# A change to a kernel

A Trainium2 kernel in raw Bass. Each change is traced through the code before it is run; then its result is given, and at the end why.

## The inputs

From the reference program:

~~~python
D_MODEL = 1024
BATCH = 1
SEQ = 256
DEPTH = 2
CHUNK = 64
D_CONV = D_MODEL // 4
CONV_WIDTH = 31
SB_HEAD_DIM = 64
D_SB = D_MODEL // 2
N_SB_HEADS = D_SB // SB_HEAD_DIM
RET_HEAD_DIM = 64
D_RET = D_MODEL // 4
N_RET_HEADS = D_RET // RET_HEAD_DIM
D_MIX = D_CONV + D_SB + D_RET
D_IN_PROJ = 2 * D_CONV + 3 * D_SB + 4 * D_RET
D_FF = ((8 * D_MODEL // 3 + 127) // 128) * 128
Q_BLOCK = 128
ROPE_BASE = 10000.0
EPS = 1e-6
GRID_W = 64
CTX_LEN = 256
N_HEADS = 8
Q_LORA = 384
KV_LORA = 256
QK_NOPE = 64
QK_ROPE = 32
V_HEAD = 64
ATTN_SCALE = (QK_NOPE + QK_ROPE) ** -0.5
HY_WIDTH = 512
HY_EMB = 17
HY_FILTER_HIDDEN = 64
HY_DECAY_MIN = -math.log(1e-2) / 1.5
HY_DECAY_MAX = -math.log(1e-2) / 0.3
D_FF_2 = 2816
N_EXPERTS = 8
TOP_K = 2
N_DENSE = (DEPTH + 1) // 2
N_MOE = DEPTH // 2
KV_START = Q_LORA
HY_START = KV_START + KV_LORA + QK_ROPE
GATE_START = HY_START + 3 * HY_WIDTH
IN_COLS = GATE_START + 2 * D_MODEL
_drawn_inputs = setup_inputs
def setup_inputs(seed=0):
    out = dict(first_inputs(seed))
    for name, value in second_inputs(seed + 1).items():
        if name != "x":
            out[name + "_2"] = value
    return out
def setup_inputs(seed=0):
    import zlib
    import numpy as np
    out = dict(_drawn_inputs(seed))
    spreads = {}
    factors = {'ffn1_norm': 2.791,
     'conv_ln_g': 4.416,
     'conv_ln_b': 5.982,
     'ret_norm_g': 5.092,
     'ffn2_norm': 4.08,
     'ctx_2': 3.856,
     'norm1_g_2': 3.638,
     'norm2_g_2': 4.852,
     'q_norm_g_2': 8.0,
     'kv_norm_g_2': 8.0,
     'w_uk_2': 2.801,
     'hy_short_b_2': 4.221,
     'hy_b1_2': 8.0,
     'hy_b2_2': 5.566,
     'hy_freq_2': 8.0,
     'hy_decay_2': 4.145,
     'final_g_2': 2.843}
    for name, (base, spread) in spreads.items():
        noise = np.random.default_rng([zlib.crc32(name.encode()), seed]).standard_normal(out[name].shape)
        drawn = base * np.exp(spread * noise) if base else spread * noise
        out[name] = __import__('jax').numpy.asarray(drawn.astype(out[name].dtype))
    for name, factor in factors.items():
        out[name] = (out[name] * factor).astype(out[name].dtype)
    return out
~~~

## The kernel

This version passes the check below. Parts that the changes do not touch are left out, as marked.

~~~python
from contextlib import ExitStack
import math
import concourse.bass as bass
from concourse import mybir
import numpy as np
F32 = mybir.dt.float32
F32R = mybir.dt.float32r
ALU = mybir.AluOpType
ACT = mybir.ActivationFunctionType
AX = mybir.AxisListType
T = 256
D = 1024
KT = D // 128
FF = 2816
NF = FF // 128
HALF = T // 2
EPS = 1e-6
CONV_W = 31
IN2 = 4256
# ... lines 20 to 25 stand in the diff
OFF = FFU
SCALE = (64 + 32) ** -0.5
TOP_K = 2
ROUND = 1.5 * 2.0 ** 23
TWO_PI_HI = 6.28125
# ... lines 31 to 42 stand in the diff
    for f in range(NF):
        out += [("gate", f), ("up", f)]
        if f >= 1:
            out.append(("down", f - 1))
    return out + [("down", NF - 1)]
FFN = ffn_order()
FFN_AT = {x: n for n, x in enumerate(FFN)}
class Heard:
# ... lines 51 to 54 left out
    def next(self, k):
        self.seen[k] += 1
        return self.base[k] + self.seen[k]
    def enter(self, loop, reg):
        per = PER[(self.name, loop)]
        self.keep = (dict(self.seen), dict(self.base))
        for k in self.seen:
            if per.get(k, 0):
                self.base[k] = self.base[k] + self.seen[k] + reg * per[k]
                self.seen[k] = 0
        self.start = dict(self.seen)
    def leave(self, loop, trips):
        per = PER[(self.name, loop)]
        seen, base = self.keep
        got = {k: self.seen[k] - self.start[k] for k in seen if self.seen[k] != self.start[k]}
        assert got == {k: v for k, v in per.items() if v}, (self.name, loop, got)
        for k in seen:
            self.seen[k] = seen[k] + trips * per.get(k, 0)
            self.base[k] = base[k]
def program(nc, A, out):
    with ExitStack() as ctx:
        def sb(name, shape, dt=F32):
            return ctx.enter_context(nc.sbuf_tensor(name, shape, dt))
        def sem(name):
            return ctx.enter_context(nc.semaphore(name))
        raw = sb("raw", [128, RAW, 1024])
        split_at = nc.sbuf_base
        whi = sb("whi", [128, SPLIT, 1024], F32R)
        wlo = sb("wlo", [128, SPLIT, 1024], F32R)
        S = nc.alloc_sbuf_tensor_at("scratch", [128, 2 * SPLIT * 1024], F32, offset=split_at)
        X = sb("X", [128, KT, T])
        C = sb("C", [128, KT, T])
        Hhi = sb("Hhi", [128, KT, T], F32R)
        Hlo = sb("Hlo", [128, KT, T], F32R)
        TT = sb("TT", [128, KT, T])
        Ghi = sb("Ghi", [128, KT, T], F32R)
        Glo = sb("Glo", [128, KT, T], F32R)
        m_at = nc.sbuf_base
        M = sb("M", [128, 42 * 256])
        sg = nc.alloc_sbuf_tensor_at("sg", [128, 2, T], F32, offset=m_at)
# ... lines 95 to 102 stand in the diff
        blk = sb("blk", [128, 128])
        perm64 = sb("perm64", [128, 128])
        perm96 = sb("perm96", [96, 96])
        selk = sb("selk", [128, 2, 96])
        mask = sb("mask", [128, 384])
# ... lines 108 to 113 left out
        MOD = sb("MOD", [128, 2, 48, 2])
        GS = sb("GS", [128, 2, 2, 2, KT])
        R = sb("R", [128, T])
        rt = sb("rt", [128, KT, NE])
        earlier = sb("earlier", [128, NE, NE])
# ... lines 119 to 137 left out
        ACC = ctx.enter_context(nc.psum_tensor("ACC", [128, KT, T], F32))
        W = ctx.enter_context(nc.psum_tensor("W", [128, 4, 512], F32))
        hs = {n: sem(n) for n in ("pe_to_act", "pe_to_dve", "act_to_pe", "act_to_dve", "dve_to_pe",
                                  "dve_to_act", "act_done", "dve_done", "dve_to_pool", "act_to_pool")}
        pe_to_act, pe_to_dve, act_to_pe, act_to_dve, dve_to_pe, dve_to_act, act_done, dve_done = (
# ... lines 143 to 145 left out
        landed = [sem(f"landed{s}") for s in range(RAW)]
        weight_high = sem("weight_high")
        weight_split = sem("weight_split")
        weight_used = sem("weight_used")
        plain_used = sem("plain_used")
# ... lines 151 to 156 stand in the diff
        def ffn_units(wg, wu, u0, wd):
            us = []
            for kind, f in FFN:
                if kind == "down":
                    us.append((wd[f * 128:(f + 1) * 128, :].rearrange("p (k n) -> p k n", k=KT), KT, 128))
                else:
                    us.append(cols(wg if kind == "gate" else wu, (u0 if kind == "up" else 0) + f * 128, 128))
            return us
# ... lines 165 to 168 left out
        KV_UNITS = [384, 512, 544]
        def in2_units(l, full):
            w = A["w_in_2"][l]
            at = ([0, 128, 256] if full else []) + KV_UNITS + ([HY0 + 128 * i for i in range(12)] if full else [])
# ... lines 173 to 186 left out
        class Place:
            def __init__(self, u, land):
                self.u, self.land = u, land
            def after(self, n, split=True):
                return Place(self.u + n if split else self.u, [x + len(range(s, n, RAW)) for s, x in enumerate(self.land)])
# ... lines 192 to 198 left out
        def places1(l):
            p = Place(layers.u + l * one.u, [x + l * y for x, y in zip(layers.land, one.land)])
            got = {}
# ... lines 202 to 207 left out
        at = Place(layers.u + 2 * one.u, [x + 2 * y for x, y in zip(layers.land, one.land)])
        for inst, l, full in MIXES:
            phases = [("ffx", FFU), ("ffc", FFU)] if inst == "c1" else []
            phases += [(inst + "in", 18 if full else 3), (inst + "qkv", 16 if full else 8)]
            phases += [(inst + "merge", 32), (inst + "out", KT)] if full else []
            for name, n in phases:
# ... lines 214 to 222 stand in the diff
                for n, (src, kt, nn) in enumerate(units):
                    s = n % RAW
                    if n >= RAW:
                        sp.wait_ge(weight_split, OFF + p.u + n - RAW + 1)
                    else:
                        j = (before - 1) - ((before - 1 - s) % RAW)
                        sp.wait_ge(weight_split, OFF + p.u - before + max(j, 0) + 1)
                    sp.dma_start(raw[:, s, 0:kt * nn].rearrange("p (k n) -> p k n", k=kt), src).then_inc(landed[s], 16)
            for n in range(MODU):
                src, kt, nn = cols(A["w_mod_2"][n // 48], n % 48 * 128, 128)
                if n >= RAW:
                    sp.wait_ge(plain_used, n - RAW + 1)
                sp.dma_start(raw[:, n % RAW, :].rearrange("p (k n) -> p k n", k=kt), src).then_inc(landed[n % RAW], 16)
            sp.wait_ge(plain_used, MODU)
# ... lines 237 to 245 left out
            before = FFU
            def phase(name, units):
# ... lines 248 to 250 left out
                before = len(units)
            for inst, l, full in MIXES:
                if inst == "c1":
                    for nm in ("ffx", "ffc"):
                        phase(nm, ffn_units(A["ffn_w_gate_2"][0], A["ffn_w_up_2"][0], 0, A["ffn_w_down_2"][0]))
                phase(inst + "in", in2_units(l, full))
                phase(inst + "qkv", qkv_units(l, full))
                if full:
# ... lines 259 to 274 stand in the diff
            heard = Heard("pool", hs)
            n_const = 0
            def const(dst, src):
                nonlocal n_const
                pool.dma_start(dst, src).then_inc(consts_in, 16)
# ... lines 280 to 286 left out
            def row(t, r0, v):
# ... lines 288 to 291 left out
            for l in range(2):
                at = 0
                for k in ("ffn1_norm", "mix_norm", "ffn2_norm", "conv_b", "conv_ln_g", "conv_ln_b", "ret_norm_g"):
                    at = row(l, at, vec(A[k][l]))
                at = row(l, at, A["conv_w"][l].rearrange("w (a b) -> (w a) b", b=128))
                assert at == 94
                row(2, 48 * l, vec(A["b_mod_2"][l]))
            at = 0
            for k in ("norm1_g_2", "norm2_g_2", "q_norm_g_2", "kv_norm_g_2", "hy_short_b_2", "hy_bias_2"):
                for l in range(2):
                    at = row(3, at, vec(A[k][l]))
# ... lines 303 to 340 left out
        ZT = S[:, 9984:11008].rearrange("p (a n) -> p a n", a=2)
        YF = S[:, 7936:9984].rearrange("p (f n) -> p f n", f=4)
        TMP = S[:, 11008:12032].rearrange("p (a n) -> p a n", a=2)
# ... lines 344 to 350 stand in the diff
        MERGE = [(KT, 128), (KT, 128), (4, 128), (4, 128)] * KT
        to_in1 = lambda n: "act"
        to_in2 = lambda full: lambda n: "act" if n < (6 if full else 3) else "dve"
        to_merge = lambda n: "act" if n % 4 < 2 else "dve"
        @block.tensor
        def _(pe):
            heard = Heard("pe", hs)
            mm = nc.tensor.matmul
            def f32(o, a, b, start=True, stop=True):
                return mm(o, a, b, start=start, stop=stop, skip_group_check=True)
            def mm3(o, wh, wl, xh, xl, start, stop, swap=False):
                for i, (a, b) in enumerate(((wh, xh), (wh, xl), (wl, xh))):
                    if swap:
                        a, b = b, a
                    last = mm(o, a, b, start=start and i == 0, stop=stop and i == 2, skip_group_check=True)
                return last
            def linear(p, units, x, to, token_major=()):
                N = len(units)
                for n, (kt, nn) in enumerate(units):
                    pe.wait_ge(weight_split, OFF + p.u + n + 1)
                    if n >= 4:
                        pe.wait_ge(hs[to(n - 4) + "_to_pe"], heard.next(to(n - 4) + "_to_pe"))
                    sl = n % SPLIT
                    xh, xl = x(n)
                    parts = [slice(0, T)] if n not in token_major else [slice(0, 128), slice(128, T)]
                    for ts in parts:
                        for k in range(kt):
                            w_h, w_l = whi[:, sl, k * nn:(k + 1) * nn], wlo[:, sl, k * nn:(k + 1) * nn]
                            o = W[0:nn, n % 4, 0:T] if len(parts) == 1 else W[:, n % 4, ts]
                            last = mm3(o, w_h, w_l, xh[:, k, ts], xl[:, k, ts], k == 0, k == kt - 1, swap=len(parts) > 1)
                    last.then_inc(weight_used, 1)
                for n in range(max(N - 4, 0), N):
                    pe.wait_ge(hs[to(n) + "_to_pe"], heard.next(to(n) + "_to_pe"))
            def norm(kt=KT):
                pe.wait_ge(act_to_pe, heard.next("act_to_pe"))
# ... lines 386 to 388 left out
            def ffn(p):
                pe.wait_ge(dve_to_pe, heard.next("dve_to_pe"))
                for n, (kind, f) in enumerate(FFN):
                    pe.wait_ge(weight_split, OFF + p.u + n + 1)
                    sl = n % SPLIT
                    if kind == "down":
                        pe.wait_ge(dve_to_pe, heard.next("dve_to_pe"))
                        for d in range(KT):
                            wh, wl = whi[:, sl, d * 128:(d + 1) * 128], wlo[:, sl, d * 128:(d + 1) * 128]
                            last = mm3(ACC[:, d, :], wh, wl, hhi[:, f % 2, :], hlo[:, f % 2, :],
                                       f == 0 and d % 2 == 0, f == NF - 1)
                    else:
                        o = W[:, f % 4, 0:T] if kind == "gate" else W[:, f % 4, T:2 * T]
                        for k in range(KT):
                            last = mm3(o, whi[:, sl, k * 128:(k + 1) * 128], wlo[:, sl, k * 128:(k + 1) * 128],
                                       Hhi[:, k, :], Hlo[:, k, :], k == 0, k == KT - 1)
                    last.then_inc(weight_used, 1)
# ... lines 406 to 477 left out
            def hyena():
# ... lines 479 to 512 left out
                last.then_inc(pe_to_dve, 1)
# ... lines 514 to 517 left out
                last.then_inc(pe_to_dve, 1)
            def mix2(inst, full):
# ... lines 520 to 525 left out
                last.then_inc(pe_to_dve, 1)
# ... lines 527 to 536 left out
                if x:
                    for h in range(8):
                        last = f32(W[0:96, h // 2, h % 2 * T:h % 2 * T + T], perm96[:, :], TT[0:96, h, :])
                    last.then_inc(pe_to_dve, 1)
                    pe.wait_ge(dve_to_pe, heard.next("dve_to_pe"))
                attention(512 if x else 256)
                hyena()
                pe.wait_ge(dve_to_pe, heard.next("dve_to_pe"))
                linear(places2[inst + "merge"], MERGE,
# ... lines 546 to 551 stand in the diff
                for a in range(2):
                    src = TOKENS + a * D + k * 128
                    last = nc.tensor.transpose(ACC[:, k, a * 128:(a + 1) * 128], S[:, src:src + 128], ident[:, :])
            last.then_inc(pe_to_act, 1)
            for t, n in enumerate((94, 94, 96, 106, 72)):
                last = nc.tensor.transpose(W[:, t // 4, t % 4 * 128:t % 4 * 128 + n], rows[0:n, t, :], ident[0:n, 0:n])
            last.then_inc(pe_to_dve, 1)
# ... lines 559 to 564 left out
            last.then_inc(pe_to_act, 1)
            pe.wait_ge(act_to_pe, heard.next("act_to_pe"))
            for n in range(MODU):
                s = n % RAW
                pe.wait_ge(landed[s], 16 * (n // RAW + 1))
# ... lines 570 to 573 left out
            f32(ACC[:, 0, 0:2], ones[:, :], CS[:, 0, :]).then_inc(weight_used, OFF)
# ... lines 575 to 593 left out
            for a in range(2):
                for k in range(KT):
                    for i, h in enumerate((Hhi, Hlo)):
                        last = f32(W[:, 0, a * NE:(a + 1) * NE], h[:, k, a * 128:(a + 1) * 128].bitcast(F32), rt[:, k, :],
# ... lines 598 to 611 stand in the diff
                for k in range(KT):
                    last = nc.tensor.transpose(W[:, 2 * a + k // 4, k % 4 * 128:k % 4 * 128 + 128],
                                               TT[:, k, a * 128:(a + 1) * 128], ident[:, :])
                last.then_inc(pe_to_act, 1)
        def splitter(eng, one_unit, units):
            at = [0]
            def upto(n):
                while at[0] < min(n, len(units)):
                    one_unit(at[0], units[at[0]])
                    at[0] += 1
            return upto
        LEAD = 4
        @block.scalar
        def _(act):
            heard = Heard("act", hs)
            A_ = nc.scalar.activation
            def link(ins):
                ins.then_inc(act_done, 1)
                act.wait_ge(act_done, heard.next("act_done"))
            def tell(name):
                A_(small[0:1, 50:51], small[0:1, 51:52], ACT.Copy)
                act.drain().then_inc(hs[name], 1)
            def split_units(p, units):
                def one_unit(n, size):
                    w, s, sl = size, n % RAW, n % SPLIT
                    act.wait_ge(landed[s], 16 * (p.land[s] + n // RAW + 1))
                    act.wait_ge(weight_used, OFF + p.u + (n - SPLIT + 1 if n >= SPLIT else 0))
                    A_(whi[:, sl, 0:w], raw[:, s, 0:w], ACT.Copy).then_inc(weight_high, 1)
                return splitter(act, one_unit, units)
# ... lines 641 to 659 left out
            def ffn(p, upto=None):
                if upto is None:
                    upto = split_units(p, [1024] * FFU)
                for f in range(NF):
                    upto(3 * f + 5)
                    act.wait_ge(weight_used, OFF + p.u + FFN_AT[("up", f)] + 1)
                    A_(sg[:, f % 2, :], W[:, f % 4, 0:T], ACT.Silu).then_inc(act_to_dve, 1)
                    act.wait_ge(dve_to_act, heard.next("dve_to_act"))
                    if f >= 2:
                        act.wait_ge(weight_used, OFF + p.u + FFN_AT[("down", f - 2)] + 1)
                    A_(hhi[:, f % 2, :], hd[:, f % 2, :], ACT.Copy).then_inc(act_to_dve, 1)
                upto(FFU)
# ... lines 672 to 757 left out
            def mix2(inst, full, l):
# ... lines 759 to 785 left out
                act.wait_ge(dve_to_act, heard.next("dve_to_act"))
# ... lines 787 to 792 left out
                upto = split_units(p, [a * b for a, b in MERGE])
                upto(LEAD)
                for n in range(len(MERGE)):
                    upto(n + 1 + LEAD)
                    if to_merge(n) == "act":
                        act.wait_ge(weight_used, OFF + p.u + n + 1)
                        evac_merge(n, W[:, n % 4, :]).then_inc(act_to_pe, 1)
                        if n % 4 == 1:
                            tell("act_to_dve")
# ... lines 802 to 807 stand in the diff
            act.wait_ge(dve_to_act, heard.next("dve_to_act"))
            for i in range(2):
                A_(CS[:, :, i], PV[:, 3, 90 + 8 * i:98 + 8 * i], ACT.Silu)
            act.wait_ge(pe_to_act, heard.next("pe_to_act"))
# ... lines 812 to 827 left out
            for inst, l, full in MIXES:
                if inst == "c1":
                    for name, st, src in (("ffx", 0, X), ("ffc", 1, C)):
                        norm(src, shift=lambda k: MOD[:, 0, 24 + k, st:st + 1], dst=Hhi)
                        ffn(places2[name])
                mix2(inst, full, l)
# ... lines 834 to 847 stand in the diff
                for b in range(2):
                    A_(S[:, a * 1024 + b * 512:a * 1024 + b * 512 + 512], W[:, 2 * a + b, :], ACT.Copy)
                tell("act_to_pool")
        @block.vector
        def _(dve):
            heard = Heard("dve", hs)
            V = nc.vector
            def link(ins):
                ins.then_inc(dve_done, 1)
                dve.wait_ge(dve_done, heard.next("dve_done"))
            def tell(name):
                V.memset(small[0:1, 48:49], 0.0)
                dve.drain().then_inc(hs[name], 1)
            def settle():
                tell("dve_done")
                dve.wait_ge(dve_done, heard.next("dve_done"))
            def split_units(p, units):
                def one_unit(n, w):
                    s, sl = n % RAW, n % SPLIT
                    dve.wait_ge(weight_high, p.u + n + 1)
                    V.tensor_tensor(wlo[:, sl, 0:w], raw[:, s, 0:w], whi[:, sl, 0:w].bitcast(F32), ALU.subtract
                                    ).then_inc(weight_split, 1)
                return splitter(dve, one_unit, units)
            def linear(p, units, to, evac, extra=None):
                upto = split_units(p, [a * b for a, b in units])
                upto(LEAD)
                for n in range(len(units)):
                    upto(n + 1 + LEAD)
                    if to(n) == "dve":
                        dve.wait_ge(weight_used, OFF + p.u + n + 1)
# ... lines 878 to 880 left out
            def norm(src, gain, kt=KT, shift=None, hi=None, lo=None, at=0, to=None, told=True):
                if told:
                    tell("dve_to_act")
                dve.wait_ge(act_to_dve, heard.next("act_to_dve"))
                link(V.reciprocal(R[:, :], R[:, :]))
                for k in range(kt):
                    ins = V.scalar_tensor_tensor((TT if to is None else to)[:, k, :], src[:, k, :], gain(k), R[:, :],
                                                 ALU.mult, ALU.mult)
                    if hi is not None:
                        ins.then_inc(dve_to_act, 1)
                if hi is None:
                    settle()
                    return
                for k in range(kt):
                    dve.wait_ge(act_to_dve, heard.next("act_to_dve"))
# ... lines 896 to 912 stand in the diff
                upto(FFU)
                dve.wait_ge(weight_used, OFF + p.u + FFU)
                for n in range(KT):
                    V.scalar_tensor_tensor(res[:, n, :], ACC[:, n, :], gate(n), res[:, n, :], ALU.mult, ALU.add)
            def split_lo(src, a, hi, lo, b, n):
                dve.wait_ge(act_to_dve, heard.next("act_to_dve"))
# ... lines 919 to 923 left out
            def mix1(p):
# ... lines 925 to 928 left out
                def conv(n):
                    if n == 3:
                        dve.wait_ge(act_to_dve, heard.next("act_to_dve"))
# ... lines 932 to 942 left out
                dve.wait_ge(pe_to_dve, heard.next("pe_to_dve"))
                for j in range(4):
                    rotate(QKR[:, j, :], QKR[:, j, :], W[:, j, 0:T], rcos, rsin, (SW[:, j, 0:T], SW[:, 4 + j, 0:T]))
                dve.wait_ge(act_to_dve, heard.next("act_to_dve"))
# ... lines 947 to 1053 left out
            def mix2(inst, full, l):
# ... lines 1055 to 1085 left out
                if x:
                    dve.wait_ge(pe_to_dve, heard.next("pe_to_dve"))
# ... lines 1088 to 1095 left out
                split_lo(U, 4, Ghi, Glo, 4, 4).then_inc(dve_to_pe, 1)
                def evac_merge(n, b):
                    j = n // 4
                    if n % 4 == 2:
                        dve.wait_ge(act_to_dve, heard.next("act_to_dve"))
# ... lines 1101 to 1107 left out
                linear(places2[inst + "merge"], MERGE, to_merge, evac_merge)
                tell("dve_to_act")
                split_lo(TT, 0, Hhi, Hlo, 0, 8).then_inc(dve_to_pe, 1)
                def evac_out(n, b):
# ... lines 1112 to 1117 stand in the diff
            V.memset(small[0:1, 51:52], 0.0)
            V.memset(onec, 1.0)
            V.memset(zeroc, 0.0)
            V.memset(halfc, 0.5).then_inc(weight_split, OFF)
            tell("dve_to_pe")
            dve.wait_ge(pe_to_dve, heard.next("pe_to_dve"))
# ... lines 1124 to 1154 left out
            for inst, l, full in MIXES:
                if inst == "c1":
                    for name, st, res in (("ffx", 0, X), ("ffc", 1, C)):
                        norm(res, lambda k: GS[:, 0, st, 1, k:k + 1], shift=lambda k: MOD[:, 0, 24 + k, st:st + 1],
                             hi=Hhi, lo=Hlo)
                        ffn(places2[name], lambda n: MOD[:, 0, 40 + n, st:st + 1], res)
                        settle()
                mix2(inst, full, l)
            norm(X, lambda k: GS[:, 1, 0, 1, k:k + 1], shift=lambda k: MOD[:, 1, 24 + k, 0:1], hi=Hhi, lo=Hlo)
# ... lines 1164 to 1173 stand in the diff
            V.tensor_tensor(more, other, own, ALU.is_gt)
            V.tensor_tensor(same, other, own, ALU.is_equal)
            settle()
            V.tensor_tensor(EL, L, small[:, 0:2].unsqueeze(2).broadcast_to([128, 2, NE]), ALU.subtract
                            ).then_inc(dve_to_act, 1)
            link(V.tensor_tensor(same, same, earlier[:, :, :].unsqueeze(1).broadcast_to([128, 2, NE, NE]), ALU.mult))
            link(V.tensor_tensor(more, more, same, ALU.add))
            link(V.tensor_reduce(rank, more, AX.X, ALU.add))
            link(V.tensor_scalar(rank, rank, TOP_K - 0.5, None, ALU.is_lt))
            dve.wait_ge(act_to_dve, heard.next("act_to_dve"))
            link(V.tensor_tensor(EL, EL, rank, ALU.mult))
# ... lines 1185 to 1201 stand in the diff
    f = np.float32
    i = np.arange(128)
    t = np.arange(T)
    ident = np.eye(128)
    tri = (i[:, None] > i[None, :]) * 1.0
    blk = (i[:, None] // 64 == i[None, :] // 64) / 64.0
    perm64 = np.zeros((128, 128))
# ... lines 1209 to 1211 left out
    half = np.arange(32)
# ... lines 1213 to 1215 left out
    perm96, selk = np.zeros((96, 96)), np.zeros((128, 2, 96))
# ... lines 1217 to 1227 left out
    mask = np.concatenate([diag, np.ones((128, 128)), diag], axis=1)
# ... lines 1229 to 1240 left out
    gs[0] = alt / (2 * T)
    tiles = lambda v: v.reshape(-1, 128, v.shape[1]).transpose(1, 0, 2).reshape(128, -1)
    dft = np.concatenate([tiles(c), tiles(snn), tiles(sn), tiles(cn), tiles(np.concatenate([gc, gs]))], axis=1)
    tl = np.linspace(0.0, 1.0, T, dtype=f)
# ... lines 1245 to 1251 stand in the diff
def kernel(**inputs):
    import concourse.bacc as bacc
    from concourse.bass_utils import run_bass_kernel_spmd
    nc = bacc.Bacc("TRN2", target_bir_lowering=False, num_devices=1)
    arrays, A = {}, {}
    for name, a in [*inputs.items(), *tables().items()]:
        a = np.ascontiguousarray(a)
        arrays[f"in_{name}"] = a
        A[name] = nc.dram_tensor(f"in_{name}", a.shape, mybir.dt.from_np(a.dtype), kind="ExternalInput").ap()
# ... lines 1261 to 1265 left out
~~~

## The check

Each version is built for the chip and then run in the instruction-level simulator with its race detector on. The run must end, and the outputs must be finite and agree with the reference within bounds. A version can fail by a data race, a semaphore race, a deadlock, NaN or inf, wrong values, a read of memory that it has not written, or a refusal by the build. The simulator fills memory that was never written with NaN and refuses most reads of bytes that still belong to an earlier tile. The race detector takes semaphore waits and drains, with what follows from them, as order. Queue order serves between TensorE's matmuls and transposes, except in the row-tile case below; on another engine it does not order a compute instruction's write after an earlier compute instruction's read, whatever the distance. It also counts as data races, when nothing orders them, two engines on one PSUM bank and 32-partition quadrant, reads included; two matmuls from different row tiles of one tiling mode into one bank and quadrant; and two Pool instructions in which different Q7 cores both read or both write the same 16 partitions, the cores being counted from each operand's start partition. A wait on an engine's compute instruction covers its earlier compute instructions. Most reads of SBUF or PSUM bytes last written under another tensor's name are refused, padding included.

## Change 1, to the kernel above

~~~diff
--- before.py
+++ after.py
@@ -20,6 +20,7 @@
 HY0 = 672
 GATE0 = 2208
 NE = 8
+ITEMS = 2 * NE
 RAW = 11
 SPLIT = 6
 FFU = 3 * NF
@@ -31,12 +32,12 @@
 TWO_PI_LO = 2 * math.pi - TWO_PI_HI
 PI_BELOW = 3.1415925
 PER = {
+    ("pe", "items"): {"act_to_pe": 3, "dve_to_pe": 26},
+    ("act", "items"): {"pe_to_act": 3, "dve_to_act": 23},
+    ("dve", "items"): {"pe_to_dve": 2, "act_to_dve": 45, "dve_done": 3},
     ("pe", "layers"): {"act_to_pe": 31, "dve_to_pe": 59},
-    ("pe", "experts"): {"dve_to_pe": 23},
     ("act", "layers"): {"pe_to_act": 7, "dve_to_act": 74, "act_done": 4},
-    ("act", "experts"): {"dve_to_act": 22},
     ("dve", "layers"): {"pe_to_dve": 4, "act_to_dve": 120, "dve_done": 45},
-    ("dve", "experts"): {"act_to_dve": 44, "dve_done": 23},
 }
 def ffn_order():
     out = []
@@ -95,8 +96,15 @@
         hd = nc.alloc_sbuf_tensor_at("hd", [128, 2, T], F32, offset=m_at + 2048)
         hhi = nc.alloc_sbuf_tensor_at("hhi", [128, 2, T], F32R, offset=m_at + 4096)
         hlo = nc.alloc_sbuf_tensor_at("hlo", [128, 2, T], F32R, offset=m_at + 6144)
-        comb = nc.alloc_sbuf_tensor_at("comb", [128, NE, T], F32, offset=m_at + 8192)
-        route = nc.alloc_sbuf_tensor_at("route", [128, 6, 128], F32, offset=m_at + 16384)
+        Yhi = nc.alloc_sbuf_tensor_at("Yhi", [128, D], F32R, offset=m_at + 8192)
+        Ylo = nc.alloc_sbuf_tensor_at("Ylo", [128, D], F32R, offset=m_at + 12288)
+        route = nc.alloc_sbuf_tensor_at("route", [128, 6, 256], F32, offset=m_at + 16384)
+        sel = nc.alloc_sbuf_tensor_at("sel", [128, 2, 128], F32R, offset=m_at + 22528)
+        selT = nc.alloc_sbuf_tensor_at("selT", [128, T], F32R, offset=m_at + 23552)
+        slots = nc.alloc_sbuf_tensor_at("slots", [128, 2 * NE, 4], F32, offset=m_at + 24576)
+        plan = nc.alloc_sbuf_tensor_at("plan", [128, 64], mybir.dt.int32, offset=m_at + 24832)
+        now = nc.alloc_sbuf_tensor_at("now", [128, 8], F32, offset=m_at + 25088)
+        kplan = sb("kplan", [128, 672])
         ident = sb("ident", [128, 128])
         ones = sb("ones", [128, 128])
         tri = sb("tri", [128, 128])
@@ -151,6 +159,7 @@
         consts_in = sem("consts_in")
         table_in = sem("table_in")
         stored = sem("stored")
+        plan_ready = sem("plan_ready")
         block = ctx.enter_context(nc.Block())
         def cols(w, n0, n, kt=KT):
             return (w[0:kt * 128, n0:n0 + n].rearrange("(k p) n -> p k n", p=128), kt, n)
@@ -214,9 +223,9 @@
                 places2[name], sizes2[name] = at, n
                 at = at.after(n)
         moe_at = at
-        def place_moe(e):
+        def place_moe(i):
             per = first.after(FFU)
-            return Place(moe_at.u + e * FFU, [x + e * y for x, y in zip(moe_at.land, per.land)])
+            return Place(moe_at.u + i * FFU, [x + i * y for x, y in zip(moe_at.land, per.land)])
         @block.sync
         def _(sp):
             def stream(units, p, before):
@@ -259,16 +268,18 @@
                     phase(inst + "merge", merge_units(l))
                     phase(inst + "out", [cols(A["w_out_2"][l], n * 128, 128) for n in range(KT)])
             sp.wait_ge(weight_split, OFF + moe_at.u)
-            with sp.Fori(0, NE) as e:
+            sp.wait_ge(plan_ready, 1)
+            with sp.Fori(0, sp.value_load(plan[0:1, 32:33], min_val=1, max_val=ITEMS)) as i:
+                e = sp.value_load(plan[0:1, bass.ds(i + 16, 1)], min_val=0, max_val=NE - 1)
                 wg, wu, wd = (lay(A[k].rearrange("o e k n -> (o e) k n"), e)
                               for k in ("moe_w_gate_2", "moe_w_up_2", "moe_w_down_2"))
-                stream(ffn_units(wg, wu, 0, wd), place_moe(e), FFU)
+                stream(ffn_units(wg, wu, 0, wd), place_moe(i), FFU)
         NT = 10
         TOKENS = 1024
         CONSTS = ((ident[:, :], "k_ident"), (tri[:, :], "k_tri"), (blk[:, :], "k_blk"), (perm64[:, :], "k_perm64"),
                   (perm96[:, :], "k_perm96"), (selk[:, :, :], "k_selk"), (mask[:, :], "k_mask"), (mcos[:, :], "k_mcos"),
                   (msin[:, :], "k_msin"), (M[:, 24 * 256:26 * 256], "k_ret"), (M[:, 26 * 256:32 * 256], "k_decay"),
-                  (earlier[:, :, :], "k_earlier"))
+                  (earlier[:, :, :], "k_earlier"), (kplan[:, :], "k_plan"))
         N_CONST = len(CONSTS) + 3 + 2 * 9 + 12 + 4 + 2
         @block.gpsimd
         def _(pool):
@@ -344,7 +355,10 @@
         P2 = S[:, 0:1024].rearrange("p (a n) -> p a n", a=2)
         PT2 = S[:, 1024:2048].rearrange("p (a n) -> p a n", a=2)
         ROT = S[:, 2048:2048 + 512].rearrange("p (a t) -> p a t", a=2)
-        DIAG = TT[:, :, :].rearrange("p k (a t) -> p k a t", a=2)
+        Y = TT[:, 0:4, :].rearrange("p k t -> p (k t)")
+        YP = ACC[:, 0:4, :].rearrange("p k t -> p (k t)")
+        TOKhi, TOKlo = (g[:, :, :].rearrange("p (a x) t -> p a (x t)", a=2) for g in (Ghi, Glo))
+        GP = ACC[:, 4:8, :].rearrange("p k (x t) -> p (k x) t", x=2)
         rn = small[:, 32:36]
         QKV = lambda full: ([(3, 96)] * 8 if full else []) + [(2, 128)] * 8
         IN2 = lambda full: [(KT, 128)] * (18 if full else 3)
@@ -546,6 +560,59 @@
                        lambda n: ((Hhi, Hlo), (Hhi, Hlo), (Ghi, Glo), (Ghi[:, 4:8, :], Glo[:, 4:8, :]))[n % 4], to_merge)
                 pe.wait_ge(dve_to_pe, heard.next("dve_to_pe"))
                 linear(places2[inst + "out"], [(KT, 128)] * KT, lambda n: (Hhi, Hlo), lambda n: "dve")
+            def gather(tok):
+                for k in range(KT):
+                    for a in range(2):
+                        last = mm(GP[:, k, :], tok[:, a, k * 128:(k + 1) * 128], sel[:, a, :], start=a == 0, stop=a == 1,
+                                  skip_group_check=True)
+                last.then_inc(pe_to_act, 1)
+            def scatter(r):
+                for d in range(4):
+                    for y in (Yhi, Ylo):
+                        at = (4 * r + d) * 128
+                        last = mm(ACC[:, 4 + d, :], y[:, at:at + 128], selT[:, :], start=y is Yhi, stop=y is Ylo,
+                                  skip_group_check=True)
+                last.then_inc(pe_to_dve, 1)
+            def item(p):
+                pe.wait_ge(act_to_pe, heard.next("act_to_pe"))
+                for n, (kind, f) in enumerate(FFN):
+                    pe.wait_ge(weight_split, OFF + p.u + n + 1)
+                    sl = n % SPLIT
+                    if kind == "down":
+                        if f == 0:
+                            pe.wait_ge(dve_to_pe, heard.next("dve_to_pe"))
+                            scatter(0)
+                        if f == NF - 2:
+                            pe.wait_ge(act_to_pe, heard.next("act_to_pe"))
+                            gather(TOKhi)
+                        if f == NF - 1:
+                            pe.wait_ge(act_to_pe, heard.next("act_to_pe"))
+                            gather(TOKlo)
+                        pe.wait_ge(dve_to_pe, heard.next("dve_to_pe"))
+                        for c in range(2):
+                            o = YP[:, c * 512:(c + 1) * 512]
+                            w_h, w_l = whi[:, sl, c * 512:(c + 1) * 512], wlo[:, sl, c * 512:(c + 1) * 512]
+                            last = mm3(o, w_h, w_l, hhi[:, f % 2, 0:128], hlo[:, f % 2, 0:128], f == 0, f == NF - 1,
+                                       swap=True)
+                    else:
+                        half = 0 if kind == "gate" else 128
+                        for k in range(KT):
+                            last = mm3(W[:, f % 4, half:half + 128], whi[:, sl, k * 128:(k + 1) * 128],
+                                       wlo[:, sl, k * 128:(k + 1) * 128], Hhi[:, k, 0:128], Hlo[:, k, 0:128],
+                                       k == 0, k == KT - 1)
+                    last.then_inc(weight_used, 1)
+                    if kind == "down" and f == 1:
+                        pe.wait_ge(dve_to_pe, heard.next("dve_to_pe"))
+                        scatter(1)
+                    if kind == "down" and f == 3:
+                        pe.wait_ge(dve_to_pe, heard.next("dve_to_pe"))
+                        for a in range(2):
+                            nc.tensor.transpose(ACC[:, 4, a * 128:(a + 1) * 128], sel[:, a, :].bitcast(F32), ident[:, :])
+                        for a in range(2):
+                            last = f32(ACC[:, 6, 0:1], sel[:, a, :].bitcast(F32), now[:, 2 + a:3 + a], a == 0, a == 1)
+                        last.then_inc(pe_to_act, 1)
+                    if kind == "down" and f == 10:
+                        pe.wait_ge(dve_to_pe, heard.next("dve_to_pe"))
             pe.wait_ge(consts_in, 16 * N_CONST)
             pe.wait_ge(dve_to_pe, heard.next("dve_to_pe"))
             for k in range(KT):
@@ -598,14 +665,38 @@
                                    k == 0 and i == 0, k == KT - 1 and i == 1)
             last.then_inc(pe_to_dve, 1)
             pe.wait_ge(dve_to_pe, heard.next("dve_to_pe"))
-            for e in range(NE):
+            for i, h in enumerate((Hhi, Hlo)):
                 for a in range(2):
-                    last = f32(W[:, e // 2, e % 2 * T + a * 128:e % 2 * T + a * 128 + 128], ones[:, :], DIAG[:, e, a, :])
-            last.then_inc(pe_to_act, 1)
-            with pe.Fori(0, NE) as e:
-                heard.enter("experts", e)
-                ffn(place_moe(e))
-                heard.leave("experts", NE)
+                    for k in range(KT):
+                        at = a * D + k * 128
+                        dst = W[:, at // 512, at % 512:at % 512 + 128] if i == 0 else ACC[:, at // T, at % T:at % T + 128]
+                        last = nc.tensor.transpose(dst, h[:, k, a * 128:(a + 1) * 128].bitcast(F32), ident[:, :])
+                last.then_inc(pe_to_act, 1)
+            pe.wait_ge(act_to_pe, heard.next("act_to_pe"))
+            pe.wait_ge(dve_to_pe, heard.next("dve_to_pe"))
+            taken = route[:, 4, 0:16].rearrange("p (a e) -> p a e", a=2)
+            f32(W[:, 0, 0:8], mask[:, 0:128], taken[:, 0, :])
+            f32(W[:, 0, 8:16], ones[:, :], taken[:, 0, :], True, False)
+            f32(W[:, 0, 8:16], mask[:, 0:128], taken[:, 1, :], False, True)
+            f32(W[:, 0, 16:24], ones[:, :], taken[:, 0, :], True, False)
+            f32(W[:, 0, 16:24], ones[:, :], taken[:, 1, :], False, True).then_inc(pe_to_dve, 1)
+            pe.wait_ge(dve_to_pe, heard.next("dve_to_pe"))
+            for c in range(4):
+                last = mm(ACC[:, c, :], selT[:, 0:128], selT[:, :], start=c % 2 == 0, stop=True, skip_group_check=True)
+            last.then_inc(pe_to_dve, 1)
+            gather(TOKhi)
+            pe.wait_ge(act_to_pe, heard.next("act_to_pe"))
+            gather(TOKlo)
+            pe.wait_ge(plan_ready, 1)
+            n_items = pe.value_load(plan[0:1, 32:33], min_val=1, max_val=ITEMS)
+            with pe.Fori(0, n_items) as i:
+                heard.enter("items", i)
+                item(place_moe(i))
+                heard.leave("items", n_items)
+            pe.wait_ge(act_to_pe, heard.next("act_to_pe"))
+            for r in range(2):
+                pe.wait_ge(dve_to_pe, heard.next("dve_to_pe"))
+                scatter(r)
             norm()
             pe.wait_ge(dve_to_pe, heard.next("dve_to_pe"))
             for a in range(2):
@@ -802,6 +893,36 @@
                 act.wait_ge(dve_to_act, heard.next("dve_to_act"))
                 split_x(TT, 0, Hhi, 0, 8)
                 linear(places2[inst + "out"], [(KT, 128)] * KT, lambda n: "dve", None)
+            def split_rows():
+                act.wait_ge(dve_to_act, heard.next("dve_to_act"))
+                A_(Yhi[:, :], Y, ACT.Copy).then_inc(act_to_dve, 1)
+            def item(p):
+                split_rows()
+                def one_unit(n, w):
+                    s, sl = n % RAW, n % SPLIT
+                    act.wait_ge(landed[s], 16 * (p.land[s] + n // RAW + 1))
+                    act.wait_ge(weight_used, OFF + p.u + n - SPLIT + 1)
+                    A_(whi[:, sl, 0:w], raw[:, s, 0:w], ACT.Copy).then_inc(weight_high, 1)
+                upto = splitter(act, one_unit, [1024] * FFU)
+                for f in range(NF):
+                    upto(3 * f + 5)
+                    act.wait_ge(weight_used, OFF + p.u + FFN_AT[("up", f)] + 1)
+                    A_(sg[:, f % 2, 0:128], W[:, f % 4, 0:128], ACT.Silu).then_inc(act_to_dve, 1)
+                    if f == NF - 1:
+                        act.wait_ge(pe_to_act, heard.next("pe_to_act"))
+                        A_(Hhi[:, :, 0:128], GP, ACT.Copy).then_inc(act_to_pe, 1)
+                    act.wait_ge(dve_to_act, heard.next("dve_to_act"))
+                    if f >= 2:
+                        act.wait_ge(weight_used, OFF + p.u + FFN_AT[("down", f - 2)] + 1)
+                    A_(hhi[:, f % 2, 0:128], hd[:, f % 2, 0:128], ACT.Copy).then_inc(act_to_dve, 1)
+                    if f == 4:
+                        act.wait_ge(pe_to_act, heard.next("pe_to_act"))
+                        A_(now[:, 4:5], ACC[:, 6, 0:1], ACT.Copy)
+                        A_(selT[:, :], ACC[:, 4, :], ACT.Copy)
+                        tell("act_to_pe")
+                upto(FFU)
+                act.wait_ge(pe_to_act, heard.next("pe_to_act"))
+                A_(Hlo[:, :, 0:128], GP, ACT.Copy).then_inc(act_to_pe, 1)
             act.wait_ge(pe_to_act, heard.next("pe_to_act"))
             for b in range(4):
                 A_(X[:, 2 * b:2 * b + 2, :], ACC[:, 2 * b:2 * b + 2, :], ACT.Copy)
@@ -834,14 +955,22 @@
             norm(X, shift=lambda k: MOD[:, 1, 24 + k, 0:1], dst=Hhi)
             act.wait_ge(dve_to_act, heard.next("dve_to_act"))
             A_(route[:, 1, 0:16], route[:, 1, 0:16], ACT.Exp).then_inc(act_to_dve, 1)
-            act.wait_ge(pe_to_act, heard.next("pe_to_act"))
-            for b in range(4):
-                A_(comb[:, 2 * b:2 * b + 2, :], W[:, b, :].rearrange("p (k t) -> p k t", k=2), ACT.Copy)
-            tell("act_to_dve")
-            with act.Fori(0, NE) as e:
-                heard.enter("experts", e)
-                ffn(place_moe(e))
-                heard.leave("experts", NE)
+            for o, dst in ((W, TOKhi), (ACC, TOKlo)):
+                act.wait_ge(pe_to_act, heard.next("pe_to_act"))
+                for b in range(4):
+                    A_(dst[:, b // 2, b % 2 * 512:b % 2 * 512 + 512],
+                       W[:, b, :] if o is W else ACC[:, 2 * b:2 * b + 2, :].rearrange("p k t -> p (k t)"), ACT.Copy)
+            tell("act_to_pe")
+            for dst in (Hhi, Hlo):
+                act.wait_ge(pe_to_act, heard.next("pe_to_act"))
+                A_(dst[:, :, 0:128], GP, ACT.Copy).then_inc(act_to_pe, 1)
+            act.wait_ge(plan_ready, 1)
+            n_items = act.value_load(plan[0:1, 32:33], min_val=1, max_val=ITEMS)
+            with act.Fori(0, n_items) as i:
+                heard.enter("items", i)
+                item(place_moe(i))
+                heard.leave("items", n_items)
+            split_rows()
             norm(X)
             for a in range(2):
                 act.wait_ge(pe_to_act, heard.next("pe_to_act"))
@@ -896,17 +1025,13 @@
                     ins = V.scalar_tensor_tensor(lo[:, at + k, :], TT[:, k, :], 0.0 if shift is None else shift(k),
                                                  hi[:, at + k, :].bitcast(F32), ALU.add, ALU.subtract)
                 ins.then_inc(dve_to_pe, 1)
-            def ffn(p, gate, res, e=None):
+            def ffn(p, gate, res):
                 upto = split_units(p, [1024] * FFU)
                 for f in range(NF):
                     upto(3 * f + 5)
                     dve.wait_ge(act_to_dve, heard.next("act_to_dve"))
-                    ins = V.tensor_tensor(hd[:, f % 2, :], sg[:, f % 2, :], W[:, f % 4, T:2 * T], ALU.mult)
-                    if e is not None:
-                        link(ins)
-                        ins = V.tensor_tensor(hd[:, f % 2, :].unsqueeze(1), hd[:, f % 2, :].unsqueeze(1),
-                                              comb[:, bass.ds(e, 1), :], ALU.mult)
-                    ins.then_inc(dve_to_act, 1)
+                    V.tensor_tensor(hd[:, f % 2, :], sg[:, f % 2, :], W[:, f % 4, T:2 * T], ALU.mult
+                                    ).then_inc(dve_to_act, 1)
                     dve.wait_ge(act_to_dve, heard.next("act_to_dve"))
                     V.tensor_tensor(hlo[:, f % 2, :], hd[:, f % 2, :], hhi[:, f % 2, :].bitcast(F32), ALU.subtract
                                     ).then_inc(dve_to_pe, 1)
@@ -1112,6 +1237,40 @@
                     V.scalar_tensor_tensor(res[:, n, :], b[:, 0:T], MOD[:, l, 16 + n, st:st + 1], res[:, n, :],
                                            ALU.mult, ALU.add).then_inc(dve_to_pe, 1)
                 linear(places2[inst + "out"], [(KT, 128)] * KT, lambda n: "dve", evac_out)
+            def select(q):
+                link(V.tensor_copy(now[:, 0:4].unsqueeze(1), slots[:, bass.ds(q, 1), :]))
+                for a in range(2):
+                    ins = V.tensor_scalar(sel[:, a, :], kplan[:, 544:672], now[:, a:a + 1], None, ALU.is_equal)
+                return ins
+            def weigh_rows():
+                link(V.tensor_scalar(Y, YP, now[:, 4:5], None, ALU.mult))
+                tell("dve_to_act")
+                dve.wait_ge(act_to_dve, heard.next("act_to_dve"))
+                V.tensor_tensor(Ylo[:, :], Y, Yhi[:, :].bitcast(F32), ALU.subtract).then_inc(dve_to_pe, 1)
+            def add_tiles(r):
+                dve.wait_ge(pe_to_dve, heard.next("pe_to_dve"))
+                for d in range(4 * r, 4 * r + 4):
+                    ins = V.scalar_tensor_tensor(X[:, d, :], ACC[:, 4 + d % 4, :], MOD[:, 1, 40 + d, 0:1], X[:, d, :],
+                                                 ALU.mult, ALU.add)
+                return ins
+            def item(p, i):
+                upto = split_units(p, [1024] * FFU)
+                dve.wait_ge(weight_used, OFF + p.u)
+                weigh_rows()
+                for f in range(NF):
+                    upto(3 * f + 5)
+                    dve.wait_ge(act_to_dve, heard.next("act_to_dve"))
+                    V.tensor_tensor(hd[:, f % 2, 0:128], sg[:, f % 2, 0:128], W[:, f % 4, 128:256], ALU.mult
+                                    ).then_inc(dve_to_act, 1)
+                    dve.wait_ge(act_to_dve, heard.next("act_to_dve"))
+                    V.tensor_tensor(hlo[:, f % 2, 0:128], hd[:, f % 2, 0:128], hhi[:, f % 2, 0:128].bitcast(F32), ALU.subtract
+                                    ).then_inc(dve_to_pe, 1)
+                    if f in (1, 3):
+                        add_tiles(f // 2).then_inc(dve_to_pe, 1)
+                    if f == 10:
+                        select(dve.value_load(plan[0:1, bass.ds(i + 1, 1)], min_val=0, max_val=ITEMS - 1)
+                               ).then_inc(dve_to_pe, 1)
+                upto(FFU)
             V.memset(ones[:, :], 1.0)
             V.memset(VP[:, :, 0:30], 0.0)
             V.memset(epsc, EPS)
@@ -1164,10 +1323,11 @@
             dve.wait_ge(pe_to_dve, heard.next("pe_to_dve"))
             L = route[:, 0, 0:16].rearrange("p (a e) -> p a e", a=2)
             EL = route[:, 1, 0:16].rearrange("p (a e) -> p a e", a=2)
-            more = route[:, 2, :].rearrange("p (a e f) -> p a e f", a=2, e=NE)
-            same = route[:, 3, :].rearrange("p (a e f) -> p a e f", a=2, e=NE)
+            more = route[:, 2, 0:128].rearrange("p (a e f) -> p a e f", a=2, e=NE)
+            same = route[:, 3, 0:128].rearrange("p (a e f) -> p a e f", a=2, e=NE)
             rank = route[:, 4, 0:16].rearrange("p (a e) -> p a e", a=2)
             link(V.tensor_copy(L, W[:, 0, 0:16].rearrange("p (a e) -> p a e", a=2)))
+            tell("dve_to_pe")
             V.tensor_reduce(small[:, 0:2], L, AX.X, ALU.max)
             other = L.unsqueeze(2).broadcast_to([128, 2, NE, NE])
             own = L.unsqueeze(3).broadcast_to([128, 2, NE, NE])
@@ -1185,17 +1345,48 @@
             link(V.tensor_reduce(small[:, 2:4], EL, AX.X, ALU.add))
             link(V.reciprocal(small[:, 2:4], small[:, 2:4]))
             link(V.tensor_tensor(EL, EL, small[:, 2:4].unsqueeze(2).broadcast_to([128, 2, NE]), ALU.mult))
-            for e in range(NE):
+            tell("dve_to_pe")
+            dve.wait_ge(pe_to_dve, heard.next("pe_to_dve"))
+            for c in range(2):
+                e8 = slice(NE * c, NE * c + NE)
                 for a in range(2):
-                    V.tensor_scalar(DIAG[:, e, a, :], ident[:, :], EL[:, a, e:e + 1], None, ALU.mult)
+                    link(V.tensor_scalar(slots[:, e8, a], W[:, 0, 8 * a:8 * a + 8], 1.0 - 128 * c, None, ALU.add))
+                    link(V.tensor_tensor(slots[:, e8, a], slots[:, e8, a], rank[:, a, :], ALU.mult))
+                    link(V.tensor_scalar(slots[:, e8, a], slots[:, e8, a], 1.0, None, ALU.subtract))
+                    V.tensor_copy(slots[:, e8, 2 + a], EL[:, a, :])
+            active, before, row = route[:, 5, 0:16], route[:, 5, 16:32], route[:, 5, 32:48]
+            for c in range(2):
+                V.tensor_scalar(active[:, NE * c:NE * c + NE], W[:, 0, 16:24], 128 * c + 0.5, None, ALU.is_gt)
+            settle()
+            square = lambda v: v.rearrange("p (a b) -> p a b", a=16)
+            m1, m2 = square(route[:, 2, :]), square(route[:, 3, :])
+            link(V.tensor_tensor(m1, square(kplan[:, 0:256]), active.unsqueeze(1).broadcast_to([128, 16, 16]), ALU.mult))
+            link(V.tensor_reduce(before, m1, AX.X, ALU.add))
+            link(V.tensor_tensor(m1, square(kplan[:, 256:512]), before.unsqueeze(1).broadcast_to([128, 16, 16]), ALU.is_equal))
+            link(V.tensor_tensor(m1, m1, active.unsqueeze(1).broadcast_to([128, 16, 16]), ALU.mult))
+            for n in range(2):
+                link(V.tensor_tensor(m2, m1, kplan[:, 512 + 16 * n:528 + 16 * n].unsqueeze(1).broadcast_to([128, 16, 16]),
+                                     ALU.mult))
+                link(V.tensor_reduce(row, m2, AX.X, ALU.add))
+                link(V.tensor_copy(plan[:, 16 * n:16 * n + 16], row))
+            link(V.tensor_reduce(row[:, 0:1], active, AX.X, ALU.add))
+            link(V.tensor_copy(plan[:, 32:33], row[:, 0:1]))
+            V.memset(now[:, 4:5], 0.0)
+            V.memset(selT[:, :].bitcast(F32), 0.0).then_inc(plan_ready, 1)
+            link(select(dve.value_load(plan[0:1, 0:1], min_val=0, max_val=ITEMS - 1)))
             tell("dve_to_pe")
-            dve.wait_ge(act_to_dve, heard.next("act_to_dve"))
-            with dve.Fori(0, NE) as e:
-                heard.enter("experts", e)
-                tell("dve_to_pe")
-                ffn(place_moe(e), lambda n: MOD[:, 1, 40 + n, 0:1], X, e)
+            dve.wait_ge(pe_to_dve, heard.next("pe_to_dve"))
+            n_items = dve.value_load(plan[0:1, 32:33], min_val=1, max_val=ITEMS)
+            with dve.Fori(0, n_items) as i:
+                heard.enter("items", i)
+                item(place_moe(i), i)
                 settle()
-                heard.leave("experts", NE)
+                heard.leave("items", n_items)
+            dve.wait_ge(weight_used, OFF + place_moe(n_items).u)
+            weigh_rows()
+            add_tiles(0).then_inc(dve_to_pe, 1)
+            add_tiles(1)
+            settle()
             norm(X, lambda k: PV[:, 3, 82 + k:83 + k])
             tell("dve_to_pe")
 def tables():
@@ -1245,7 +1436,10 @@
     ph = (f(2.0 * math.pi / T) * t.astype(f))[:, None] * np.linspace(1e-4, 7, 8, dtype=f)
     hyz = np.concatenate([tl[:, None], np.cos(ph.astype(np.float64)), -np.sin(ph.astype(np.float64))], axis=-1).T
     earlier = np.broadcast_to((np.arange(NE)[:, None] > np.arange(NE)[None, :]) * 1.0, (128, NE, NE))
-    got = dict(k_ident=ident, k_tri=tri, k_blk=blk, k_perm64=perm64, k_perm96=perm96, k_selk=selk, k_mask=mask,
+    q = np.arange(16)
+    lists = [(q[None, :] < q[:, None]) * 1.0, np.broadcast_to(q[:, None], (16, 16)), q, q % NE, np.arange(128)]
+    plan = np.broadcast_to(np.concatenate([v.ravel() for v in lists]), (128, 672))
+    got = dict(k_plan=plan, k_ident=ident, k_tri=tri, k_blk=blk, k_perm64=perm64, k_perm96=perm96, k_selk=selk, k_mask=mask,
                k_mcos=mcos, k_msin=msin, k_ret=ret, k_decay=decay.reshape(128, -1), k_dft=dft, k_hyz=hyz,
                k_negt=-tl.reshape(2, 128).T, k_earlier=earlier)
     return {k: np.ascontiguousarray(v, dtype=f) for k, v in got.items()}
~~~

### Trace

1. Inventory.
- `PER`: "experts" becomes "items".
- Tensors: `comb` goes; `Yhi`, `Ylo`, a wider `route`, `sel`, `selT`, `slots`, `plan` and `now` alias `M`; `kplan` is new space.
- Sync: new semaphore `plan_ready`, a dynamic trip count, and expert `e` loaded from `plan`.
- Views: `Y` on TT, `YP` on ACC 0..3, `GP` on ACC 4..7, TOKhi/TOKlo on Ghi/Glo.
- PE: gather, scatter, item, token transposes, prefix counts and clearing of ACC.
- ACT: split_rows, item, TOK copies.
- DVE: select, weigh_rows, add_tiles, item, plan arithmetic; `ffn` loses `e`.
- Tables: `k_plan`.

2. Space. From m_at: Yhi 8192..12288, Ylo ..16384, route 6*256*4 = 6144 ..22528, sel ..23552, selT ..24576, slots ..24832, plan ..25088, now ..25120. M has 43008 bytes, and no range overlaps another or `hlo` (6144..8192). `kplan` adds 2688 bytes per partition. The neighbouring allocations are partly left out, so the total cannot be formed. Its columns are 256+256+16+16+128 = 672, and `N_CONST` uses len(CONSTS), so the extra DMA is counted.

3. Counts per item.
- PE waits act_to_pe at the start, at down 20 and at down 21: 3. Its dve_to_pe waits are 22, plus scatter(0), scatter(1), the transpose and the wait after down 10: 26.
- ACT waits pe_to_act at f=4, at f=21 and at the end: 3. Its dve_to_act waits are 1+22 = 23.
- DVE waits pe_to_dve 2 times and act_to_dve 1+44 = 45. Its dve_done waits are the weigh link, the select link and settle: 3.

All match PER, so the assert in leave holds.

4. Are the increments in the same sequence as the waits? DVE sends weigh, hlo0, hlo1, add0, hlo2, hlo3, add1, hlo4..hlo10, select, hlo11 and on. PE waits weigh, runs scatter(0), waits hlo0, hlo1 and add0, runs scatter(1), waits hlo2, hlo3 and add1, transposes, and waits hlo4..hlo10 and select. ACT sends selT's tell, Hhi, Hlo; PE takes them at down 20, at down 21 and at the next start. PE sends transpose, gather hi, gather lo, and ACT consumes them in that order.

5. Prologue. PE takes three dve_to_pe waits: logits copied, weights ready, selection ready. DVE tells after L, after EL and after `link(select(...))`. pe_to_dve carries logits, counts and clearing; DVE waits for each. pe_to_act carries TOKhi, TOKlo and two gathers; ACT takes four. The token transposes overwrite W bank 0 only after DVE has told that L is copied. The count matmuls reuse that bank after ACT's tell. Closed.

6. Can the early blocking deadlock? Unit indices are gate f at 3f-1, up f at 3f, down f-1 at 3f+1. At f=0 both splitters reach 5 units, so down 0 (index 4) can run scatter(0). DVE blocks at f=1 in add_tiles(0) with 8 units split. At f=3 it needs scatter(1), after down 1 (index 7), already split. ACT at f=4 has split 17 and waits for transposes after down 3 (index 13). DVE can supply hlo3 and add1 without a later ACT step. At f=21 ACT waits for gather hi, issued before down 20 (index 64) waits for hlo20; PE needs only the old selT signal. No cycle appears.

7. Weight slots. ACT now waits `OFF + p.u + n - SPLIT + 1` even for n=0, which is p.u-5. FFU = 66 is a multiple of 6, so slot 0's prior unit is 60 and 61 units done is exactly that bound. Before item 0 the phase has 8 units, and slot 0 was last used by unit 6. Does p.u-5 come too early there? ACT has already taken pe_to_act from transposes and gathers issued on PE after that linear, so all its reads are covered. wlo follows through `weight_high`.

8. PSUM. ACC is four banks: YP is banks 0 and 1, GP banks 2 and 3, W the other four. Down writes YP after weigh's signal; weigh reads YP after `weight_used` reaches p.u. Scatter(0) writes banks 2 and 3 after Hlo's act_to_pe, and scatter(1) after add0. Transposes follow add1, and gather hi follows ACT's tell, which drains its reads of ACC 4 and 6. Gather lo follows the Hhi copy. Each accumulation group finishes before another in its bank starts, so cleared has_written bits, as the Trainium skill's PSUM page defines them, harm none. YP's two 512-column groups lie in separate banks. In the clearing, c=1 and c=3 have start False on bits cleared by c=0 and c=2, so they overwrite with zeros.

9. Overwrites in SBUF. `sel` and `now[:,0:4]` change at DVE f=10. The act_to_dve wait there follows up 10, hence PE's transposes after down 3. The next gather reads the new selection, waited on after down 10. `selT` changes at ACT f=4, after the transpose signal, hence after scatter(1). Hhi changes after gather hi, behind gate 21 and up 21; Hlo likewise. `hd` at f is rewritten after up f, behind down f-2 and its hlo wait, so the same-engine read of `hd` is ordered through PE. Y is rewritten after settle.

10. First item. `YP` is zero, and `now[:,4:5]` and `selT` are zeroed before `plan_ready` and the drain. Item 0 therefore adds zero, and its real tokens are gathered before the loop. The final weigh_rows and two scatters deliver the last item; `weight_used` with `place_moe(n_items).u` covers its last down.

11. Routing values. slots[q] for c is prefix-128c for taken tokens, and -1 minus nothing else for the rest: (x*0)-1 = -1, never equal to 0..127. Active tests total > 128c+0.5. `before` counts earlier active items; the equality matrix yields q in plan[0:16] and q%8 in plan[16:32], with the count in plan[32]. At i=15 the next index is 16, holding an expert 0..7, still within bounds. Is `mask[:, 0:128]` strict? The line for `diag` is left out. An inclusive triangle still gives distinct positions 1..count, harmful only at certain totals such as 128; this stays unsettled.

12. Swapped down: lhsT is hhi [128,128 slots], rhs is the weight [128,512], output one bank. Scatter has Y [slots, features] against selT [slots, tokens], giving features by tokens for X. The slot weight `sel.T @ now[:,2+a]` is on slots. It is scaled once in weigh_rows, then multiplied by MOD in add_tiles. Correct.

13. Builder questions. `selT` as F32R is zeroed through `.bitcast(F32)` and then fed to a matmul; the Trainium skill does not say whether this is refused. value_load with a register index and `trips * per` on a loaded value are likewise not settled here. `plan` is written by linked copies before each reader's `plan_ready` wait, or before DVE's own load.

14. Forecast. No ordering or arithmetic fault was found. The riskiest new access is `sel` overwritten at f=10, closed by the wait chain through up 10. Residual risk lies in the hidden `diag`, the space total and the builder. The version is expected to pass.

Verdict before the run: it passes the check (chance of passing: 76 in 100).

### Result

The version passed the check.

## Why change 1 passed

A near version failed with a data race:

~~~text
PsumBankConflict: PSUM bank conflict (core 0): DVE READ(ACC) and the earlier PE WRITE(ACC) both use PSUM bank 0, partitions 0-31, and nothing orders them: the earlier instruction is PE instruction #17260 and engine DVE is only synchronized with PE instructions through #17258.
Prior Instruction I-19101 :  PE Matmult out=[dt.float32@ACC_set+256:[[2048, 128], [1, 256]]] in=[dt.float32r@selT_58_set:[[256, 128], [1, 256]], dt.float32r@selT_58_set:[[256, 128], [1, 128]]] start_tensor_calc=False stop_tensor_calc=True tile_size=(128, 128) tile_position=(0, 0) 
[cut]
~~~

From that version to this one:

~~~diff
--- before.py
+++ after.py
@@ -683,5 +683,6 @@
             pe.wait_ge(dve_to_pe, heard.next("dve_to_pe"))
             for c in range(4):
-                mm(ACC[:, c, :], selT[:, 0:128], selT[:, :], start=c % 2 == 0, stop=True, skip_group_check=True)
+                last = mm(ACC[:, c, :], selT[:, 0:128], selT[:, :], start=c % 2 == 0, stop=True, skip_group_check=True)
+            last.then_inc(pe_to_dve, 1)
             gather(TOKhi)
             pe.wait_ge(act_to_pe, heard.next("act_to_pe"))
@@ -1375,4 +1376,5 @@
             link(select(dve.value_load(plan[0:1, 0:1], min_val=0, max_val=ITEMS - 1)))
             tell("dve_to_pe")
+            dve.wait_ge(pe_to_dve, heard.next("pe_to_dve"))
             n_items = dve.value_load(plan[0:1, 32:33], min_val=1, max_val=ITEMS)
             with dve.Fori(0, n_items) as i:
~~~

The fragile place is item 0's first read of `YP`. In `weigh_rows`, DVE reads ACC banks 0 and 1, which PE has just cleared with four matmuls on `selT`.

The wait before it, `dve.wait_ge(weight_used, OFF + p.u)`, orders later items after the previous item's down matmuls. At item 0, however, `p.u` is `moe_at.u`. That count is complete once the last projection is done, and the clearing matmuls add nothing to `weight_used`.

The clearing is covered by `last.then_inc(pe_to_dve, 1)` after the four matmuls and by DVE's `dve.wait_ge(pe_to_dve, heard.next("pe_to_dve"))` before its loop. The wait covers c=0 to c=3, since the increment sits on the last of them and a wait on an engine's compute instruction covers its earlier compute instructions.

The near version lacks exactly these two lines. Its message names PE instruction #17260 writing `ACC_set+256`, which is c=1 in bank 0, against a DVE READ(ACC), with DVE synchronized only through #17258. The read is likely `V.tensor_scalar(Y, YP, now[:, 4:5], None, ALU.mult)` at item 0, as the part of the message shown here prints no DVE instruction. The deciding rule comes from the check and the message: two engines on one bank and quadrant need an order. The Trainium skill's PSUM page states the same bank-and-quadrant hazard.

On a chip. No chip run of this version is shown, and a pass in the simulator leaves that open.

The trace in hindsight. The forecast was right. Step 5 decided it: "pe_to_dve carries logits, counts and clearing; DVE waits for each". One formula is false at its ends: step 6 puts gate f at 3f-1, up f at 3f and down f-1 at 3f+1, but `ffn_order` gives gate 0 and up 0 the indices 0 and 1 and down 21 the index 65. The indices that step 6 uses for its argument (4, 7, 13 and 64) are right, so its conclusion stands. The account of the tie is incomplete, though: step 8 gives `weight_used` reaching `p.u` as the order for reading `YP`, which at item 0 does not cover the clearing, and step 10 says `YP` is zero without naming the wait. The last step ranked `sel` as riskiest instead. The pass settles for the build and simulator the space total, the F32R bitcast and the register loads that steps 2 and 13 left open. Step 11's doubt about the left-out `diag` is settled only for the totals this run met.

To carry over. When a loop is pipelined so that its first trip consumes a buffer prepared before the loop, check that the wait used for the previous trip's writer also covers the preparing writes, and if not, that another wait (or, on the same engine, an explicit drain) covers them.
